# Semaphore assignment for the PLE gate-weight loads at the hand-over from the feed-forward stage to the final stage

A Trainium2 kernel in raw Bass, reviewed for correctness before it was run.

## The reference

~~~python
import jax, jax.numpy as jnp
from jax import lax
import numpy as np
import math
D_MODEL = 1024
BATCH = 1
SEQ = 1024
DEPTH = 2
N_META = 16
N_MIXERS = 2
N_CONV_LAYERS = (DEPTH + 1) // 2
N_GLA_LAYERS = DEPTH // 2
DN_ALPHA = (2 * DEPTH) ** 0.25
DN_BETA = (8 * DEPTH) ** -0.25
LN_EPS = 1e-5
RMS_EPS = 1e-6
CONV_CH = D_MODEL
CONV_TAPS = 31
CONV_IN = 3 * CONV_CH
GLA_HEADS = 4
GLA_DK = D_MODEL // 2
GLA_DV = D_MODEL
GLA_HK = GLA_DK // GLA_HEADS
GLA_HV = GLA_DV // GLA_HEADS
GLA_GATE_RANK = 16
GLA_TAU = 16.0
GLA_CHUNK = 64
GLA_IN = 2 * GLA_DK + 2 * GLA_DV + GLA_GATE_RANK
def layer_norm(x, g, b):
    xf = x.astype(jnp.float32)
    mu = jnp.mean(xf, axis=-1, keepdims=True)
    xc = xf - mu
    var = jnp.mean(xc * xc, axis=-1, keepdims=True)
    y = xc * lax.rsqrt(var + LN_EPS) * g.astype(jnp.float32) + b.astype(jnp.float32)
    return y.astype(x.dtype)
def conformer_mixer(h, w_in, b_in, w_dw, b_dw, norm_g, norm_b, w_out, b_out):
    u = h @ w_in + b_in
    a, ga, z = jnp.split(u, 3, axis=-1)
    glu = a * jax.nn.sigmoid(ga)
    c = lax.conv_general_dilated(
        glu, w_dw[:, None, :].astype(glu.dtype), window_strides=(1,),
        padding=[(CONV_TAPS - 1, 0)], dimension_numbers=('NWC', 'WIO', 'NWC'),
        feature_group_count=CONV_CH) + b_dw
    c = jax.nn.silu(layer_norm(c, norm_g, norm_b))
    return (c * jax.nn.silu(z)) @ w_out + b_out
def _gla_chunk_step(S, inp):
    qc, kc, vc, gc = inp
    bc = jnp.cumsum(gc, axis=1)
    o_inter = jnp.einsum('bthd,bhde->bthe', qc * jnp.exp(bc), S)
    causal = jnp.tril(jnp.ones((GLA_CHUNK, GLA_CHUNK), dtype=bool))
    diff = bc[:, :, None] - bc[:, None, :]
    decay = jnp.exp(jnp.where(causal[None, :, :, None, None], diff, -jnp.inf))
    att = jnp.einsum('bthd,bshd,btshd->bhts', qc, kc, decay)
    o_intra = jnp.einsum('bhts,bshe->bthe', att, vc)
    b_last = bc[:, -1]
    S_new = jnp.exp(b_last)[..., None] * S + jnp.einsum(
        'bshd,bshe->bhde', kc * jnp.exp(b_last[:, None] - bc), vc)
    return S_new, o_inter + o_intra
def gla_mixer(h, w_in, w_a2, b_a, norm_g, w_out):
    B, L, _ = h.shape
    u = h @ w_in
    q, k, v, r, a1 = jnp.split(
        u, [GLA_DK, 2 * GLA_DK, 2 * GLA_DK + GLA_DV, 2 * GLA_DK + 2 * GLA_DV], axis=-1)
    glog = jax.nn.log_sigmoid((a1 @ w_a2 + b_a).astype(jnp.float32)) / GLA_TAU
    pad = GLA_CHUNK - N_META
    n_chunks = (L + pad) // GLA_CHUNK
    def prep(t, hd):
        t = jnp.pad(t.astype(jnp.float32), ((0, 0), (pad, 0), (0, 0)))
        return t.reshape(B, n_chunks, GLA_CHUNK, GLA_HEADS, hd).transpose(1, 0, 2, 3, 4)
    qs = prep(q, GLA_HK) * (GLA_HK ** -0.5)
    ks = prep(k, GLA_HK)
    vs = prep(v, GLA_HV)
    gs = prep(glog, GLA_HK)
    S0 = jnp.zeros((B, GLA_HEADS, GLA_HK, GLA_HV), jnp.float32)
    _, o = lax.scan(_gla_chunk_step, S0, (qs, ks, vs, gs))
    o = o.transpose(1, 0, 2, 3, 4).reshape(B, n_chunks * GLA_CHUNK, GLA_HEADS, GLA_HV)[:, pad:]
    o = o * lax.rsqrt(jnp.mean(o * o, axis=-1, keepdims=True) + RMS_EPS) * norm_g.astype(jnp.float32)
    o = o.reshape(B, L, GLA_DV).astype(h.dtype)
    return (o * jax.nn.silu(r)) @ w_out
def first_inputs(seed: int = 0) -> dict:
    key = jax.random.key(seed)
    ks = jax.random.split(key, 20)
    nrm = jax.random.normal
    f32 = jnp.float32
    Lc, Lg = N_CONV_LAYERS, N_GLA_LAYERS
    return {
        "x": nrm(ks[0], (BATCH, SEQ, D_MODEL), f32),
        "meta": nrm(ks[1], (N_META, D_MODEL), f32),
        "conv_w_in": nrm(ks[2], (Lc, D_MODEL, CONV_IN), f32) * D_MODEL ** -0.5,
        "conv_b_in": nrm(ks[3], (Lc, CONV_IN), f32) * 0.02,
        "conv_w_dw": nrm(ks[4], (Lc, CONV_TAPS, CONV_CH), f32) * CONV_TAPS ** -0.5,
        "conv_b_dw": nrm(ks[5], (Lc, CONV_CH), f32) * 0.02,
        "conv_norm_g": 1.0 + 0.02 * nrm(ks[6], (Lc, CONV_CH), f32),
        "conv_norm_b": nrm(ks[7], (Lc, CONV_CH), f32) * 0.02,
        "conv_w_out": nrm(ks[8], (Lc, CONV_CH, D_MODEL), f32) * (CONV_CH ** -0.5 * DN_BETA),
        "conv_b_out": nrm(ks[9], (Lc, D_MODEL), f32) * 0.02,
        "gla_w_in": nrm(ks[10], (Lg, D_MODEL, GLA_IN), f32) * D_MODEL ** -0.5,
        "gla_w_a2": nrm(ks[11], (Lg, GLA_GATE_RANK, GLA_DK), f32) * GLA_GATE_RANK ** -0.5,
        "gla_b_a": nrm(ks[12], (Lg, GLA_DK), f32) * 0.02,
        "gla_norm_g": 1.0 + 0.02 * nrm(ks[13], (Lg, GLA_HV), f32),
        "gla_w_out": nrm(ks[14], (Lg, GLA_DV, D_MODEL), f32) * (GLA_DV ** -0.5 * DN_BETA),
        "post_ln_g": 1.0 + 0.02 * nrm(ks[15], (DEPTH, D_MODEL), f32),
        "post_ln_b": nrm(ks[16], (DEPTH, D_MODEL), f32) * 0.02,
    }
def first_block(x, meta, conv_w_in, conv_b_in, conv_w_dw, conv_b_dw, conv_norm_g, conv_norm_b,
              conv_w_out, conv_b_out, gla_w_in, gla_w_a2, gla_b_a, gla_norm_g, gla_w_out,
              post_ln_g, post_ln_b):
    B = x.shape[0]
    h = jnp.concatenate(
        [jnp.broadcast_to(meta[None].astype(x.dtype), (B, N_META, D_MODEL)), x], axis=1)
    for i in range(DEPTH):
        j = i // N_MIXERS
        if i % N_MIXERS == 0:
            y = conformer_mixer(h, conv_w_in[j], conv_b_in[j], conv_w_dw[j], conv_b_dw[j],
                                conv_norm_g[j], conv_norm_b[j], conv_w_out[j], conv_b_out[j])
        else:
            y = gla_mixer(h, gla_w_in[j], gla_w_a2[j], gla_b_a[j], gla_norm_g[j], gla_w_out[j])
        h = layer_norm(DN_ALPHA * h + y, post_ln_g[i], post_ln_b[i])
    return h[:, N_META:]
DEPTH_2 = 1
D_PLE = 256
D_MIX = D_MODEL
ATTN_HEADS = 8
HEAD_DIM = 64
D_ATTN = ATTN_HEADS * HEAD_DIM
POOL_WINDOWS = (2, 4, 8, 16)
POOL_GROUPS = len(POOL_WINDOWS)
D_POOL = D_MIX - D_ATTN
POOL_CH = D_POOL // POOL_GROUPS
D_IN = 3 * D_ATTN + ATTN_HEADS + D_POOL
D_FF = int(math.ceil(8 * D_MODEL / 3 / 256) * 256)
Q_BLOCK = 128
def rms_norm(x, g):
    xf = x.astype(jnp.float32)
    y = xf * lax.rsqrt(jnp.mean(xf * xf, axis=-1, keepdims=True) + RMS_EPS)
    return (y * g.astype(jnp.float32)).astype(x.dtype)
def forgetting_attention(q, k, v, log_f):
    b, s, h, dh = q.shape
    scale = 1.0 / math.sqrt(dh)
    c = jnp.cumsum(log_f, axis=1).transpose(0, 2, 1)
    nb = s // Q_BLOCK
    qb = q.reshape(b, nb, Q_BLOCK, h, dh).transpose(1, 0, 2, 3, 4)
    cb = c.reshape(b, h, nb, Q_BLOCK).transpose(2, 0, 1, 3)
    starts = jnp.arange(nb, dtype=jnp.int32) * Q_BLOCK
    kpos = jnp.arange(s, dtype=jnp.int32)
    def one_block(args):
        q_i, c_i, s0 = args
        scores = jnp.einsum('bqhd,bkhd->bhqk', q_i, k).astype(jnp.float32) * scale
        scores = scores + c_i[:, :, :, None] - c[:, :, None, :]
        qpos = s0 + jnp.arange(Q_BLOCK, dtype=jnp.int32)
        causal = kpos[None, :] <= qpos[:, None]
        scores = jnp.where(causal, scores, -jnp.inf)
        probs = jax.nn.softmax(scores, axis=-1).astype(v.dtype)
        return jnp.einsum('bhqk,bkhd->bqhd', probs, v)
    out = lax.map(one_block, (qb, cb, starts))
    return out.transpose(1, 0, 2, 3, 4).reshape(b, s, h * dh)
def multiscale_pool(u, w_pool, pool_scale):
    b, s, _ = u.shape
    uf = u.astype(jnp.float32)
    cs = jnp.cumsum(uf, axis=1)
    pos = jnp.arange(s, dtype=jnp.int32)
    outs = []
    for g, w in enumerate(POOL_WINDOWS):
        lo, hi = g * POOL_CH, (g + 1) * POOL_CH
        cs_g = cs[:, :, lo:hi]
        cs_shift = jnp.pad(cs_g, ((0, 0), (w, 0), (0, 0)))[:, :s]
        count = jnp.minimum(pos + 1, w).astype(jnp.float32)[None, :, None]
        outs.append((cs_g - cs_shift) / count - uf[:, :, lo:hi])
    y = jnp.stack(outs, axis=2).astype(u.dtype)
    y = jnp.einsum('bsgc,gcd->bsgd', y, w_pool).reshape(b, s, D_POOL)
    return y * pool_scale
def second_inputs(seed: int = 0) -> dict:
    key = jax.random.key(seed)
    ks = jax.random.split(key, 24)
    f32 = jnp.float32
    def nrm(k, shape, fan_in):
        return jax.random.normal(k, shape, f32) * (fan_in ** -0.5)
    def gain(k, shape):
        return 1.0 + 0.05 * jax.random.normal(k, shape, f32)
    return {
        "x": jax.random.normal(ks[0], (BATCH, SEQ, D_MODEL), f32),
        "p": jax.random.normal(ks[1], (DEPTH_2, BATCH, SEQ, D_PLE), f32),
        "g_mix_pre": gain(ks[2], (DEPTH_2, D_MODEL)),
        "w_in": nrm(ks[3], (DEPTH_2, D_MODEL, D_IN), D_MODEL),
        "b_forget": jax.random.uniform(ks[4], (DEPTH_2, ATTN_HEADS), f32, 1.0, 4.0),
        "g_attn_grp": gain(ks[5], (DEPTH_2, D_ATTN)),
        "g_pool_grp": gain(ks[6], (DEPTH_2, D_POOL)),
        "w_pool": nrm(ks[7], (DEPTH_2, POOL_GROUPS, POOL_CH, POOL_CH), POOL_CH),
        "pool_scale": 1.0 + 0.1 * jax.random.normal(ks[8], (DEPTH_2, D_POOL), f32),
        "w_out": nrm(ks[9], (DEPTH_2, D_MIX, D_MODEL), D_MIX),
        "g_mix_post": gain(ks[10], (DEPTH_2, D_MODEL)),
        "g_ffn_pre": gain(ks[11], (DEPTH_2, D_MODEL)),
        "w_ffn_gate": nrm(ks[12], (DEPTH_2, D_MODEL, D_FF), D_MODEL),
        "w_ffn_up": nrm(ks[13], (DEPTH_2, D_MODEL, D_FF), D_MODEL),
        "w_ffn_down": nrm(ks[14], (DEPTH_2, D_FF, D_MODEL), D_FF),
        "g_ffn_post": gain(ks[15], (DEPTH_2, D_MODEL)),
        "w_ple_proj": nrm(ks[16], (DEPTH_2, D_PLE, D_MODEL), D_PLE),
        "g_ple": gain(ks[17], (DEPTH_2, D_MODEL)),
        "w_ple_gate": nrm(ks[18], (DEPTH_2, D_MODEL, D_MODEL), D_MODEL),
    }
def second_block(x, p, g_mix_pre, w_in, b_forget, g_attn_grp, g_pool_grp, w_pool, pool_scale,
              w_out, g_mix_post, g_ffn_pre, w_ffn_gate, w_ffn_up, w_ffn_down, g_ffn_post,
              w_ple_proj, g_ple, w_ple_gate):
    b, s, _ = x.shape
    h = x
    for i in range(DEPTH_2):
        hn = rms_norm(h, g_mix_pre[i])
        z = hn @ w_in[i]
        o = 0
        q = z[..., o:o + D_ATTN].reshape(b, s, ATTN_HEADS, HEAD_DIM); o += D_ATTN
        k = z[..., o:o + D_ATTN].reshape(b, s, ATTN_HEADS, HEAD_DIM); o += D_ATTN
        v = z[..., o:o + D_ATTN].reshape(b, s, ATTN_HEADS, HEAD_DIM); o += D_ATTN
        f_logit = z[..., o:o + ATTN_HEADS]; o += ATTN_HEADS
        u = z[..., o:o + D_POOL]
        log_f = jax.nn.log_sigmoid(f_logit.astype(jnp.float32) + b_forget[i].astype(jnp.float32))
        a = forgetting_attention(q, k, v, log_f)
        m = multiscale_pool(u, w_pool[i], pool_scale[i])
        mix = jnp.concatenate([rms_norm(a, g_attn_grp[i]), rms_norm(m, g_pool_grp[i])], axis=-1)
        h = h + rms_norm(mix @ w_out[i], g_mix_post[i])
        hn = rms_norm(h, g_ffn_pre[i])
        ff = (jax.nn.silu(hn @ w_ffn_gate[i]) * (hn @ w_ffn_up[i])) @ w_ffn_down[i]
        h = h + rms_norm(ff, g_ffn_post[i])
        e = rms_norm(p[i] @ w_ple_proj[i], g_ple[i])
        h = h + jax.nn.sigmoid(h @ w_ple_gate[i]) * e
    return h
def setup_inputs(seed=0):
    out = dict(first_inputs(seed))
    for name, value in second_inputs(seed + 1).items():
        if name != "x":
            out[name + "_2"] = value
    return out
def reference(
    x, meta, conv_w_in, conv_b_in, conv_w_dw, conv_b_dw, conv_norm_g, conv_norm_b, conv_w_out,
    conv_b_out, gla_w_in, gla_w_a2, gla_b_a, gla_norm_g, gla_w_out, post_ln_g, post_ln_b, p_2,
    g_mix_pre_2, w_in_2, b_forget_2, g_attn_grp_2, g_pool_grp_2, w_pool_2, pool_scale_2,
    w_out_2, g_mix_post_2, g_ffn_pre_2, w_ffn_gate_2, w_ffn_up_2, w_ffn_down_2, g_ffn_post_2,
    w_ple_proj_2, g_ple_2, w_ple_gate_2,
):
    x = first_block(
        x, meta, conv_w_in, conv_b_in, conv_w_dw, conv_b_dw, conv_norm_g, conv_norm_b,
        conv_w_out, conv_b_out, gla_w_in, gla_w_a2, gla_b_a, gla_norm_g, gla_w_out, post_ln_g,
        post_ln_b,
    )
    return second_block(
        x, p_2, g_mix_pre_2, w_in_2, b_forget_2, g_attn_grp_2, g_pool_grp_2, w_pool_2,
        pool_scale_2, w_out_2, g_mix_post_2, g_ffn_pre_2, w_ffn_gate_2, w_ffn_up_2,
        w_ffn_down_2, g_ffn_post_2, w_ple_proj_2, g_ple_2, w_ple_gate_2,
    )
_drawn_inputs = setup_inputs
def setup_inputs(seed=0):
    import zlib
    import numpy as np
    out = dict(_drawn_inputs(seed))
    spreads = {}
    factors = {'conv_b_in': 8.0,
     'conv_b_dw': 8.0,
     'conv_norm_g': 8.0,
     'conv_norm_b': 8.0,
     'gla_b_a': 8.0,
     'gla_norm_g': 25.161,
     'g_ple_2': 3.591,
     'conv_b_out': 2.79}
    for name, (base, spread) in spreads.items():
        noise = np.random.default_rng([zlib.crc32(name.encode()), seed]).standard_normal(out[name].shape)
        drawn = base * np.exp(spread * noise) if base else spread * noise
        out[name] = __import__('jax').numpy.asarray(drawn.astype(out[name].dtype))
    for name, factor in factors.items():
        out[name] = (out[name] * factor).astype(out[name].dtype)
    return out
~~~

## The kernel before

This version failed with a semaphore race:

~~~text
SemaphoreRace: Activation (I-12677) waits for semaphore $110 matrix_in >= 32, which can be met by SP (I-577) (incremented it to 32) and also by SP (I-583) (incremented it to 48): on hardware the wait may pass after either.
~~~

Parts that the change does not touch are left out, as marked.

~~~python
from contextlib import ExitStack
import concourse.bass as bass
from concourse import mybir
ALU = mybir.AluOpType
ACT = mybir.ActivationFunctionType
F32 = mybir.dt.float32
F32R = mybir.dt.float32r
I32 = mybir.dt.int32
P = 128
D = 1024
SEQ = 1024
META = 16
T = META + SEQ
KT = D // P
NX = SEQ // P
HALF = 512
TAPS = 31
SIDE_TAPS = 7
PAD = TAPS - 1
ALPHA = 4 ** 0.25
LN_EPS = 1e-5
RMS_EPS = 1e-6
UNIT = 256
GH, GK, GV = 4, 128, 256
TAU = 16.0
RANK = 16
LEVELS = 7
AH, AD = 8, 64
FPAIRS = 22
MASKED = 1e30
BIG = 3e38
TILES = [(0, META)] + [(META + P * j, P) for j in range(NX)]
# ... lines 33 to 35 left out
U_CONV, U_CO, U_GQK, U_GV, U_GR, U_AQK, U_AU, U_AV, U_FFN, U_END = 0, 12, 16, 20, 24, 32, 36, 38, 40, 42
U_R, U_GO = (U_GR, U_GR + 1, U_GR + 2, U_GR + 4), (U_GR + 3, U_GR + 5, U_GR + 6, U_GR + 7)
U_Z = (U_CO + 1, U_CO + 3, U_GQK, U_GQK + 1, U_GO[0], U_GO[1], U_GO[3])
U_F = (U_FFN, U_FFN + 1)
# ... lines 40 to 49 left out
def hybrid_block(nc, I, out):
    ctx = ExitStack()
    with ctx:
# ... lines 53 to 55 left out
        def sem(name):
            return ctx.enter_context(nc.semaphore(name))
# ... lines 58 to 61 left out
        SLOT = 2 * KT * UNIT * 4
# ... lines 63 to 67 left out
        NV = TAPS + 6
# ... lines 69 to 78 left out
        SLOTS = [S0, S0 + SLOT, S0 + 2 * SLOT, Z0, Z0 + SLOT, W0]
# ... lines 80 to 92 left out
        CO_SLOTS = (0, 1, 2, 5)
# ... lines 94 to 116 left out
        GO_SLOTS = (3, 4, 2, 0)
# ... lines 118 to 159 left out
        SUM_AT = {1: S0 + 2 * SLOT, 2: B0 + 16384, 3: B0, 4: S0 + SLOT}
        sum_h = {n: at(f"sum{n}_h", [P, 4, HALF], o, F32R) for n, o in SUM_AT.items()}
        sum_l = {n: at(f"sum{n}_l", [P, 4, HALF], o + 8192, F32R) for n, o in SUM_AT.items()}
        sum_f = {n: at(f"sum{n}_f", [P, 4, HALF], o + 8192) for n, o in SUM_AT.items()}
        ple_raw = [at("ple_raw0", [P, 4, D], B0 + 16384), at("ple_raw1", [P, 4, D], S0 + 2 * SLOT)]
        ple_h = [at("ple_h0", [P, 4, D], B0, F32R), at("ple_h1", [P, 4, D], S0 + SLOT, F32R)]
        ple_l = [at("ple_l0", [P, 4, D], B0 + 16384, F32R), at("ple_l1", [P, 4, D], S0 + 2 * SLOT, F32R)]
# ... lines 167 to 177 left out
        PS = ctx.enter_context(nc.psum_tensor("PS", [P, 8, 512], F32))
# ... lines 179 to 182 left out
        h1_rows = nc.dram_tensor("h1_rows", (SEQ, D), F32, kind="Internal").ap()
        h2_rows = nc.dram_tensor("h2_rows", (SEQ, D), F32, kind="Internal").ap()
        h3_rows = nc.dram_tensor("h3_rows", (SEQ, D), F32, kind="Internal").ap()
        cum_rows = nc.dram_tensor("cum_rows", (AH, SEQ), F32, kind="Internal").ap()
# ... lines 187 to 199 left out
        Y5, Y7, Y9 = 9, 17, 25
        matrix_in, gain_in = sem("matrix_in"), sem("gain_in")
        matrix_hi, matrix_lo = sem("matrix_hi"), sem("matrix_lo")
        M9 = 4
        W9 = 16
        G5, G6, G7, G9 = 48, 96, 160, 192
        rows_in, rows_out = [sem(f"rows_in{s}") for s in range(3)], [sem(f"rows_out{s}") for s in range(3)]
        ROWS5, ROWS7, ROWS9 = 48, 112, 176
        H1_OUT, H2_OUT, H3_OUT, OUT = [32, 48, 48], [32, 48], [96, 112], [160, 176]
        dve_own, act_own, pool_own = Chain(sem("dve_own")), Chain(sem("act_own")), Chain(sem("pool_own"))
        raw_z_ready, raw_f_ready = sem("raw_z_ready"), sem("raw_f_ready")
        def raw_of(u):
            if u in U_Z:
                return raw_z, raw_z_ready, U_Z
            if u in U_F:
                return raw_f, raw_f_ready, U_F
            return raw, raw_ready, [v for v in range(U_END) if v not in U_Z + U_F]
        def load_rows(sp, u, w, q):
# ... lines 218 to 354 left out
        FIRST = (5, 7, 8)
# ... lines 356 to 370 left out
        VEC_TAPS = TAPS - SIDE_TAPS
        N_SIDE = KT * SIDE_TAPS
        TAP_LAG = 9
# ... lines 374 to 568 left out
        QK_SLOTS = (4, 1, 0, 1)
        h1_done = sem("h1_done")
        STATS, MEAN, VAR, STD, RSTD = stat[:, 0:12], stat[:, 12:13], stat[:, 13:14], stat[:, 14:15], stat[:, 15:16]
# ... lines 572 to 687 left out
        NV_TILES = len(TILES)
# ... lines 689 to 792 left out
        EARLY = 2 * NX
        META_AT = 3 * NV_TILES
        SS_O = stat[:, 20:52]
        GROUPS = [range(0, 4), range(4, LEVELS)]
        ARGS = [arg_a, arg_b]
        PAIR_BANK = [1, 6]
# ... lines 799 to 828 left out
        R_STEPS = 3 * KT
        R_FIRST, R_BEFORE, R_BETWEEN = 6, 8, 2
# ... lines 831 to 1071 left out
        BETWEEN = {0: [(U_GO[0], GO_SLOTS[0])], 2: [(U_R[3], 1)], 4: [(U_GO[1], GO_SLOTS[1])],
# ... lines 1073 to 1259 left out
        B_F = stat[0:AH, 76:77]
        N_QK = 8
        FIRST_SCORES = 10
# ... lines 1263 to 1354 left out
        SPREAD, POOLED, SUMMED = 1, 2, 3
        SPREAD_LEFT, SQUARED, SS_LEFT = 1, 2, 3
        SUMS, ATTN_LEFT, POOL_LEFT = 1, 2, 3
        def of_turn(turn, part):
            return 3 * turn + part
        LAST_SUM = of_turn(NX, 1)
# ... lines 1361 to 1363 left out
        W_SCALED = 4 + KT
        MIX_STD, MIX_RSTD = [LAST_SUM, LAST_SUM + 2], [of_turn(NX, 0) + 1, of_turn(NX, 0) + 2]
        W_HIGH_AT = {10: 0, 11: 1, 13: 2, 17: 3, 21: 4, 25: 5, 29: 6}
        W_LOW_AT = {28: 0, 32: 1, 36: 2, 44: 3}
        X_LOW_AT = {8 * t + 24: t for t in range(5)}
        FILL_AT = range(20, 32)
        STEPS = NX * AH
        PAIRS = STEPS // 2
        SPLIT = STEPS - AH
        PER = AH // 2
# ... lines 1374 to 1400 left out
        ROW_TERMS = [(e, k, m) for e in range(2) for k in range(4 * e, 4 * e + 4) for m in range(3)]
# ... lines 1402 to 1618 left out
        def attn_pool(pool):
# ... lines 1620 to 1649 left out
            for s in range(AH, STEPS):
# ... lines 1651 to 1654 left out
                if turn == 1:
                    if h == 0:
                        pool.wait_ge(matrix_in, 16)
                        pool.wait_ge(gain_in, G6 + 64)
                    w = mo_raw[:, h, :]
# ... lines 1660 to 1680 left out
        def mix_out_sync(sp):
            sp.wait_ge(v6_tile, 2 * NX)
            sp.wait_ge(prob_turned, 2)
            sp.dma_start(mo_raw[:], I["w_out_2"][0].rearrange("(k p) n -> p k n", p=P)).then_inc(matrix_in, 16)
            sp.wait_ge(pv_done, STEPS)
            for s in range(2):
# ... lines 1687 to 1777 left out
                if j in (1, 3):
                    act.wait_ge(w_low, NX)
                    unit_high(act, U_FFN + j // 2, j // 2)
            high(NX - 2)
            high(NX - 1)
        def mix_out_vector(dve):
            def inverses(first, end):
                dve.wait_ge(tail_act, MIX_STD[end - NX + 1])
                nc.vector.reciprocal(mix_ss[:, first:end, :], mix_ss[:, first:end, :]).then_inc(tail_dve, 1)
            inverses(0, NX - 1)
            dve.wait_ge(gain_in, G7 + 32)
            def low(j):
                cols = block_cols(row_of(j))
                dve.wait_ge(part_hi, N7 + j + 1)
                nc.vector.tensor_tensor(xl7[:, :, cols], blocks(6), xh7[:, :, cols].bitcast(F32), ALU.subtract)\
                    .then_inc(part_lo, 1)
            for j in range(NX):
                y = scaled7[j % 2]
                dve.wait_ge(dense_done, Y7 + j + 1)
                dve.wait_ge(attn_half_left, j + 1)
                dve.wait_ge(tail_dve, MIX_RSTD[j == NX - 1])
                nc.vector.scalar_tensor_tensor(out=y[:], in0=banks(half_bank(j, 1), 2), scalar=mix_ss[:, j, 1:2], in1=y[:],
                                               op0=ALU.mult, op1=ALU.add).then_inc(dense_left, 1)
                dve.wait_ge(y7_std, j + 1)
                dve_own.step(dve, nc.vector.reciprocal(stat[:, 2:3], stat[:, 1:2]))
                dve_own.step(dve, nc.vector.scalar_tensor_tensor(out=y[:], in0=y[:], scalar=stat[:, 2:3], in1=gain7[0][:],
                                                                 op0=ALU.mult, op1=ALU.mult))
                x = rows7[j % 2]
                dve.wait_ge(rows_in[j % 2], ROWS7 + 16 * (j // 2 + 1))
                nc.vector.tensor_tensor(x[:], x[:], y[:], ALU.add).then_inc(h3_done, 1)
                if j >= 2:
                    low(j - 2)
                dve.wait_ge(h3_std, j + 1)
                dve_own.step(dve, nc.vector.reciprocal(stat[:, 18:19], stat[:, 17:18]))
                nc.vector.scalar_tensor_tensor(out=normed7[j % 2][:], in0=rows7[j % 2][:], scalar=stat[:, 18:19],
                                               in1=gain7[1][:], op0=ALU.mult, op1=ALU.mult).then_inc(n7_done, 1)
                if j == 1:
                    inverses(NX - 1, NX)
            low(NX - 2)
            low(NX - 1)
        def mix_out_pool(pool):
            for j in (1, 3):
                unit_low(pool, U_FFN + j // 2, j // 2)
        (silu_done, combined, ff_hi, ff_lo, dn_tile, dn_left, sum_made) = (
            sem(s) for s in ("silu_done", "combined", "ff_hi", "ff_lo", "dn_tile", "dn_left", "sum_made"))
        HALVES = 2 * NX
        OPS0, PROD0, SILU0, COMB0, TERM0 = U_FFN + 2, 4, 2, 2, sum(2 * g + 4 for g in range(4)) + NX
        DN0 = NX
        OP_SLOT = (0, 1, 2, 3, 4, 0, 1)
        def ring(o):
            n = OP_SLOT[o]
            if n == 4:
                return ring4[0][:], ring4[1][:]
            return tuple(x[:, n, HALF:].rearrange("p (k n) -> p k n", k=4) for x in (xh7, xl7))
        B11, B12, B21, B22 = (raw[:, 4 * k:4 * k + 4, n * P:(n + 1) * P] for k in range(2) for n in range(2))
        OP_AT = (B11, B11, B21, B11, B12, B22, B21)
        def act_part(k, n):
            return tuple(x[:, 4 * k:4 * k + 4, n * HALF:(n + 1) * HALF] for x in (xh7, xl7))
        ACT_OF = (lambda: act_part(0, 0), lambda: (sum_h[2], sum_l[2]), lambda: act_part(1, 0), lambda: (sum_h[1], sum_l[1]),
                  lambda: (sum_h[3], sum_l[3]), lambda: (sum_h[4], sum_l[4]), lambda: act_part(1, 1))
        OP_BANK = (0, 1, 0, 2, 3, 4, 5)
        def dn_place(n, by_rows=False):
            return divmod(n, 2) if by_rows else (n % NX, n // NX)
        def op_ready(i, o):
            return i * 7 + (OPS0 + o + 1)
        def prod_done(i, o):
            return i * 7 + (PROD0 + o + 1)
        def silu_at(i, n):
            return i * 3 + (SILU0 + n)
        def comb_at(i, n):
            return i * 9 + (COMB0 + n)
        def ffn_sync(sp):
            def load_pair(q):
                for n, name in enumerate(("w_ffn_gate_2", "w_ffn_up_2")):
                    sp.dma_start(raw[:, :, n * P:(n + 1) * P], I[name][0][:, q * P:(q + 1) * P].rearrange("(k p) n -> p k n", p=P))\
                        .then_inc(raw_ready, 16)
            def load_down(q):
                sp.dma_start(dn_raw[:], I["w_ffn_down_2"][0][q * P:(q + 1) * P, :]).then_inc(raw_f_ready, 16)
            sp.wait_ge(dense_done, Y7 + NX)
            load_pair(2)
            sp.wait_ge(ff_tile, 2)
            load_down(0)
            for q in range(1, FPAIRS):
                sp.wait_ge(w_low, DN0 + 2 * q)
                load_down(q)
                if 2 <= q < FPAIRS - 1:
                    sp.wait_ge(unit_ready, op_ready(q - 2, 6))
                    load_pair(q + 1)
        RAW0 = raw_count(U_AV + 1)
        DN_RAW0 = 32
        def pair_raw(i):
            return i * 32 + (RAW0 + 32)
        def down_raw(i):
            return i * 16 + (DN_RAW0 + 48)
        def ffn_pool(pool):
            def term(i, n, out, a, b, op):
                nc.gpsimd.tensor_tensor(out, a, b, op).then_inc(pool_own.sem, 1)
            def term_at(i, n):
                return i * 4 + (TERM0 + n)
            def low(i, o):
                pool.wait_ge(unit_hi, op_ready(i, o))
                hi, lo = ring(o)
                nc.gpsimd.tensor_tensor(lo, OP_AT[o], hi.bitcast(F32), ALU.subtract).then_inc(unit_ready, 1)
            def down_low(count, half):
                pool.wait_ge(w_high, count)
                cols = slice(half * HALF, (half + 1) * HALF)
                nc.gpsimd.tensor_tensor(dnl[:, cols], dn_raw[:, cols], dnh[:, cols].bitcast(F32), ALU.subtract).then_inc(w_low, 1)
            def first_operands(i):
                pool.wait_ge(raw_ready, pair_raw(i))
                term(i, 1, B12, B22, B12, ALU.subtract)
                low(i, 0)
                pool.wait_ge(pool_own.sem, term_at(i, 1))
                pool.wait_ge(unit_ready, op_ready(i, 0))
                term(i, 2, B11, B12, B11, ALU.add)
                pool.wait_ge(pool_own.sem, term_at(i, 2))
                low(i, 1)
            def body(i, last=False):
                low(i, 2)
                pool.wait_ge(unit_ready, op_ready(i, 2))
                term(i, 3, B21, B21, B11, ALU.subtract)
                pool.wait_ge(pool_own.sem, term_at(i, 3))
                term(i, 4, B11, B22, B11, ALU.subtract)
                pool.wait_ge(pool_own.sem, term_at(i, 4))
                for o in range(3, 7):
                    low(i, o)
                down_low(i * 2 + (DN0 + 5), 0)
                if not last:
                    first_operands(i + 1)
                down_low(i * 2 + (DN0 + 6), 1)
            down_low(DN0 + 1, 0)
            down_low(DN0 + 2, 1)
            first_operands(0)
            down_low(DN0 + 3, 0)
            down_low(DN0 + 4, 1)
            body(0)
            with pool.Fori(0, FPAIRS - 4) as r:
                body(r + 1)
            body(FPAIRS - 3, True)
            for q in range(4):
                ple_low(pool, nc.gpsimd, q).then_inc(matrix_lo, 1)
        def ffn_tensor(pe):
            def classic(slot, t, bank):
                channel_tile(wh[slot], wl[slot], t, CHUNKS2, bank, (xh7, xl7)).then_inc(ff_tile, 1)
            def down(p, n, by_rows=False):
                j, half = dn_place(n, by_rows)
                pe.wait_ge(w_low, p * 2 + (DN0 + half + 1))
                pe.wait_ge(ff_lo, p * 2 + (1 + j // 4))
                pe.wait_ge(dn_left, p * HALVES + (n + 1))
                cols, rows = slice(half * HALF, (half + 1) * HALF), slice(j * P, (j + 1) * P)
                products([(ffh[:, rows], ffl[:, rows], dnh[:, cols], dnl[:, cols])], [(0, HALF)],
                         lambda c, cn: PS[:, 6 + n % 2, :]).then_inc(dn_tile, 1)
            def half_product(o, part):
                (sh, sl), (mh, ml) = ring(o), ACT_OF[o]()
                for k in range(2 * part, 2 * part + 2):
                    for m, (s, x) in enumerate(((sh, mh), (sh, ml), (sl, mh))):
                        ins = nc.tensor.matmul(PS[:, OP_BANK[o], :], s[:, k, :], x[:, k, :], start=k == 0 and m == 0,
                                               stop=k == 3 and m == 2)
                return ins
            def body(i, first=False):
                n = 0
                for o, (before, behind) in enumerate(((0, 1), (1, 1), (1, 2), (1, 2), (2, 0), (1, 1), (2, 1))):
                    pe.wait_ge(unit_ready, op_ready(i, o))
                    if o == 2:
                        pe.wait_ge(silu_done, silu_at(i, 1))
                    elif not first:
                        pe.wait_ge(combined, comb_at(i - 1, {0: 1, 1: 2, 3: 4, 4: 5, 5: 6, 6: 8}[o]))
                    if first and o in (1, 3, 4, 5):
                        pe.wait_ge(matrix_lo, {1: 3, 3: 3, 4: 3, 5: 4}[o])
                    half_product(o, 0)
                    for _ in range(before):
                        down(i + 1, n)
                        n += 1
                    half_product(o, 1).then_inc(ff_tile, 1)
                    for _ in range(behind):
                        down(i + 1, n)
                        n += 1
            pe.wait_ge(unit_ready, U_FFN + 2)
            classic(1, 0, 4)
            pe.wait_ge(silu_done, 1)
            classic(1, 1, 0)
            for n in range(HALVES):
                down(0, n)
            pe.wait_ge(combined, 2)
            pe.wait_ge(silu_done, 2)
            body(0, True)
            with pe.Fori(0, FPAIRS - 4) as r:
                body(r + 1)
            body(FPAIRS - 3)
            turn_p(pe)
            for n in range(HALVES):
                down(FPAIRS - 1, n, True)
        A_, B_, C_, D_ = (scratch[:, n, :] for n in range(4))
        def pair_part(q):
            return scratch[:].rearrange("p (c e) n -> p e c n", e=2)[:, 1 - q]
        def ffn_scalar(act):
            def sum_high(n, count):
                act.wait_ge(sum_made, count)
                nc.scalar.copy(sum_h[n][:], sum_f[n][:]).then_inc(matrix_hi, 1)
            def high(i, o):
                nc.scalar.copy(ring(o)[0], OP_AT[o]).then_inc(unit_hi, 1)
            def down_high(p, half):
                act.wait_ge(raw_f_ready, p * 16 + (DN_RAW0 + 16))
                cols = slice(half * HALF, (half + 1) * HALF)
                nc.scalar.copy(dnh[:, cols], dn_raw[:, cols]).then_inc(w_high, 1)
            def ff_high(p, half, src, need):
                act.wait_ge(combined, need)
                act.wait_ge(dn_tile, p * HALVES)
                nc.scalar.copy(ffh[:, half * HALF:(half + 1) * HALF], src).then_inc(ff_hi, 1)
            def body(i, last=False):
                act.wait_ge(ff_tile, prod_done(i, 0))
                act.wait_ge(ff_lo, i * 2 + 3)
                nc.scalar.copy(A_, PS[:, 0, :]).then_inc(silu_done, 1)
                high(i, 2)
                if isinstance(i, int) and i == 0:
                    sum_high(4, 4)
                act.wait_ge(pool_own.sem, i * 4 + (TERM0 + 4))
                for o in range(3, 7):
                    if o == 6:
                        act.wait_ge(ff_tile, prod_done(i, 1))
                    high(i, o)
                act.wait_ge(combined, comb_at(i, 1))
                nc.scalar.activation(D_, D_, ACT.Silu).then_inc(silu_done, 1)
                act.wait_ge(dn_tile, i * HALVES + (HALVES + NX))
                down_high(i + 2, 0)
                if last:
                    ple_high(act, 0)
                else:
                    act.wait_ge(raw_ready, pair_raw(i + 1))
                    act.wait_ge(ff_tile, prod_done(i, 5))
                    high(i + 1, 0)
                ff_high(i + 2, 0, A_, comb_at(i, 7))
                if not last:
                    act.wait_ge(pool_own.sem, i * 4 + (TERM0 + 6))
                    act.wait_ge(ff_tile, prod_done(i, 6))
                    high(i + 1, 1)
                act.wait_ge(combined, comb_at(i, 8))
                nc.scalar.activation(B_, B_, ACT.Silu).then_inc(silu_done, 1)
                ff_high(i + 2, 1, C_, comb_at(i, 9))
                down_high(i + 2, 1)
            sum_high(1, 1)
            sum_high(3, 2)
            for t in range(2):
                act.wait_ge(ff_tile, t + 1)
                nc.scalar.activation(pair_part(t), PS[:, 2 * t:2 * t + 2, :], ACT.Silu).then_inc(silu_done, 1)
            for half in range(2):
                down_high(0, half)
            sum_high(2, 3)
            act.wait_ge(combined, 1)
            nc.scalar.copy(ffh[:].rearrange("p (c n) -> p c n", c=2), pair_part(0)).then_inc(ff_hi, 2)
            act.wait_ge(raw_ready, pair_raw(0))
            act.wait_ge(ff_tile, PROD0)
            act.wait_ge(matrix_lo, 2)
            high(0, 0)
            act.wait_ge(pool_own.sem, TERM0 + 2)
            high(0, 1)
            act.wait_ge(dn_tile, NX)
            down_high(1, 0)
            ff_high(1, 0, A_, COMB0)
            ff_high(1, 1, C_, COMB0)
            down_high(1, 1)
            body(0)
            with act.Fori(0, FPAIRS - 4) as r:
                body(r + 1)
            body(FPAIRS - 3, True)
            ple_high(act, 1)
        def ple_high(act, n):
            act.wait_ge(matrix_in, W9 + 16 * (n + 1))
            act.wait_ge(ff_tile, prod_done(FPAIRS - 3, 4 + n))
            for q in range(2):
                rows = slice(2 * q, 2 * q + 2)
                nc.scalar.copy(ple_h[n][:, rows, :], ple_raw[n][:, rows, :]).then_inc(matrix_hi, 1)
        def ple_low(eng, ops, q):
            eng.wait_ge(matrix_hi, M9 + q + 1)
            n, rows = q // 2, slice(2 * (q % 2), 2 * (q % 2) + 2)
            return ops.tensor_tensor(ple_l[n][:, rows, :], ple_raw[n][:, rows, :], ple_h[n][:, rows, :].bitcast(F32), ALU.subtract)
        def ffn_vector(dve):
            nc.vector.memset(stat[:, 88:89], 0.0).then_inc(dn_left, 2)
            def sum_begin(n, x, y, op):
                nc.vector.tensor_tensor(sum_f[n][:], x[0], y[0].bitcast(F32), op).then_inc(sum_made, 1)
            def sum_rest(n, count, x, y, op):
                dve.wait_ge(matrix_hi, count)
                f = sum_f[n][:]
                dve_own.step(dve, nc.vector.tensor_tensor(f, f, sum_h[n][:].bitcast(F32), ALU.subtract))
                dve_own.step(dve, nc.vector.tensor_tensor(f, f, x[1], ALU.add))
                nc.vector.tensor_tensor(sum_l[n][:], f, y[1].bitcast(F32), op).then_inc(matrix_lo, 1)
            def f32(x):
                return tuple(a.bitcast(F32) for a in x)
            def of_sum(n):
                return sum_h[n][:], sum_l[n][:]
            def product(t):
                dve.wait_ge(ff_tile, t + 3)
                dve.wait_ge(silu_done, t + 1)
                x = pair_part(t)
                nc.vector.tensor_tensor(x, x, PS[:, 4 * (1 - t):4 * (1 - t) + 2, :], ALU.mult).then_inc(combined, 1)
            def add_down(p, first, last, by_rows=False):
                for n in range(first, last):
                    j, half = dn_place(n, by_rows)
                    dve.wait_ge(dn_tile, p * HALVES + (n + 1))
                    x = ff_acc[:, j, half * HALF:(half + 1) * HALF]
                    if isinstance(p, int) and p == 0:
                        ins = nc.vector.tensor_copy(x, PS[:, 6 + n % 2, :])
                    else:
                        ins = nc.vector.tensor_tensor(x, x, PS[:, 6 + n % 2, :], ALU.add)
                    ins.then_inc(dn_left, 1)
            def combine(i, n, out, x, y, op=ALU.add):
                nc.vector.tensor_tensor(out, x, y, op).then_inc(combined, 1)
            def ff_low(p, half, src):
                dve.wait_ge(ff_hi, p * 2 + (half + 1))
                cols = slice(half * HALF, (half + 1) * HALF)
                nc.vector.tensor_tensor(ffl[:, cols], src, ffh[:, cols].bitcast(F32), ALU.subtract).then_inc(ff_lo, 1)
            def body(i):
                first = isinstance(i, int) and i == 0
                p = i + 1
                if first:
                    sum_begin(4, f32(act_part(1, 0)), of_sum(2), ALU.subtract)
                add_down(p, 0, 4)
                dve.wait_ge(silu_done, silu_at(i, 1))
                dve.wait_ge(ff_tile, prod_done(i, 2))
                combine(i, 1, D_, A_, PS[:, 0, :])
                combine(i, 2, A_, A_, PS[:, 1, :])
                if first:
                    sum_rest(4, 4, f32(act_part(1, 0)), of_sum(2), ALU.subtract)
                add_down(p, 4, 11)
                dve.wait_ge(ff_tile, prod_done(i, 4))
                dve.wait_ge(combined, comb_at(i, 2))
                combine(i, 3, B_, A_, PS[:, 3, :])
                combine(i, 4, A_, A_, PS[:, 2, :])
                dve.wait_ge(combined, comb_at(i, 4))
                combine(i, 5, C_, A_, PS[:, 3, :])
                add_down(p, 11, 13)
                dve.wait_ge(ff_tile, prod_done(i, 5))
                dve.wait_ge(combined, comb_at(i, 5))
                combine(i, 6, A_, A_, PS[:, 4, :])
                dve.wait_ge(silu_done, silu_at(i, 2))
                dve.wait_ge(combined, comb_at(i, 6))
                combine(i, 7, A_, A_, D_, ALU.mult)
                add_down(p, 13, HALVES)
                dve.wait_ge(ff_tile, prod_done(i, 6))
                combine(i, 8, B_, B_, PS[:, 5, :])
                ff_low(i + 2, 0, A_)
                dve.wait_ge(silu_done, silu_at(i, 3))
                combine(i, 9, C_, C_, B_, ALU.mult)
                dve.wait_ge(combined, comb_at(i, 9))
                ff_low(i + 2, 1, C_)
            x21, x22, x11 = f32(act_part(0, 1)), act_part(1, 1), act_part(0, 0)
            sum_begin(1, x21, x22, ALU.add)
            sum_begin(3, f32(x11), act_part(0, 1), ALU.subtract)
            sum_rest(1, 1, x21, x22, ALU.add)
            sum_rest(3, 2, f32(x11), act_part(0, 1), ALU.subtract)
            for s in range(2):
                dve.wait_ge(rows_out[s], H3_OUT[s] + 64)
            dve.wait_ge(unit_ready, U_FFN + 2)
            dve.wait_ge(matrix_lo, 1)
            sum_begin(2, f32(of_sum(1)), x11, ALU.subtract)
            product(0)
            sum_rest(2, 3, f32(of_sum(1)), x11, ALU.subtract)
            dve.wait_ge(ff_hi, 2)
            nc.vector.tensor_tensor(ffl[:].rearrange("p (c n) -> p c n", c=2), pair_part(0),
                                    ffh[:].rearrange("p (c n) -> p c n", c=2).bitcast(F32), ALU.subtract).then_inc(ff_lo, 2)
            product(1)
            add_down(0, 0, HALVES)
            ff_low(1, 0, A_)
            ff_low(1, 1, C_)
            dve.wait_ge(matrix_lo, 3)
            body(0)
            with dve.Fori(0, FPAIRS - 4) as r:
                body(r + 1)
            body(FPAIRS - 3)
            add_down(FPAIRS - 1, 0, HALVES, True)
        p_in = sem("p_in")
        (p_turned, p_ready, ff_std, ff_n, h4_done, h4_turned, act9_hi, act9_lo) = (
            sem(s) for s in ("p_turned", "p_ready", "ff_std", "ff_n", "h4_done", "h4_turned", "act9_hi", "act9_lo"))
        (e_done, e_std, e_n, gated9, out_ready) = (
            sem(s) for s in ("e_done", "e_std", "e_n", "gated9", "out_ready"))
        def final_sync(sp):
            last = FPAIRS - 3
            w_gate = I["w_ple_gate_2"][0].rearrange("(h k p) n -> h p k n", p=P, h=2)
            sp.wait_ge(ff_tile, prod_done(last, 1))
            sp.dma_start(ple_raw[0][:], w_gate[0]).then_inc(matrix_in, 16)
            sp.wait_ge(ff_tile, prod_done(last, 2))
            sp.dma_start(p_stage[:, :, 0:2 * P], I["p_2"][0, 0].rearrange("(j p) n -> p j n", p=P)).then_inc(p_in, 16)
            sp.wait_ge(unit_ready, op_ready(last, 6))
            sp.dma_start(w_ple_proj[:], I["w_ple_proj_2"][0].rearrange("(k p) n -> p k n", p=P)).then_inc(gain_in, 16)
            sp.wait_ge(ff_tile, prod_done(last, 3))
            sp.dma_start(ple_raw[1][:], w_gate[1]).then_inc(matrix_in, 16)
            sp.wait_ge(ff_tile, prod_done(last, 6))
            for s, name in enumerate(("g_ffn_post_2", "g_ple_2")):
                sp.dma_start(gain9[s][:], bcast_row(I[name][0], D)).then_inc(gain_in, 16)
            for s in range(2):
                sp.dma_start(rows9[s][:], row_tile(h3_rows, s)).then_inc(rows_in[s], 16)
            for j in range(NX):
                s = j % 2
                if j + 2 < NX:
                    sp.wait_ge(h4_done, j + 1)
                    sp.dma_start(rows9[s][:], row_tile(h3_rows, j + 2)).then_inc(rows_in[s], 16)
                sp.wait_ge(out_ready, j + 1)
                sp.dma_start(row_tile(out[0], j), out_row[s][:]).then_inc(rows_out[s], 16)
            for s in range(2):
                sp.wait_ge(rows_out[s], OUT[s] + 64)
        def turn_p(pe):
            pe.wait_ge(p_in, 16)
            pe.wait_ge(combined, comb_at(FPAIRS - 3, 5))
            for k in range(2):
                for j in range(NX):
                    last = nc.tensor.transpose(PS[:, 2 * k + j // 4, (j % 4) * P:(j % 4 + 1) * P], p_stage[:, j, k * P:(k + 1) * P],
                                               ident[:])
            last.then_inc(p_turned, 1)
        def final_tensor(pe):
            def embed(j):
                after(pe, e_n, j)
                for k in range(2):
                    for half in range(2):
                        last = nc.tensor.matmul(PS[:, 6 + half, :], p_t[:, k, j * P:(j + 1) * P],
                                                w_ple_proj[:, k, half * HALF:(half + 1) * HALF], start=k == 0, stop=k == 1)
                last.then_inc(e_done, 1)
            def turn(j):
                pe.wait_ge(h4_done, j + 1)
                after(pe, act9_lo, j)
                turn_row(ff_acc[:, j, :], P, 4).then_inc(h4_turned, 1)
            pe.wait_ge(gain_in, G9 + 48)
            pe.wait_ge(p_ready, 1)
            pe.wait_ge(dn_left, 2 + FPAIRS * HALVES)
            embed(0)
            turn(0)
            pe.wait_ge(matrix_lo, M9 + 4)
            pe.wait_ge(act9_hi, 1)
            dense_stage(lambda k: act9h[0][:, k, :], lambda k: ple_h[k // 4][:, k % 4, :], 0, first=True)
            dense_stage(lambda k: act9h[0][:, k, :], lambda k: ple_l[k // 4][:, k % 4, :], 0)
            turn(1)
            pe.wait_ge(act9_lo, 1)
            dense_stage(lambda k: act9l[0][:, k, :], lambda k: ple_h[k // 4][:, k % 4, :], 0, last=True).then_inc(dense_done, 1)
            embed(1)
            for j in range(1, NX):
                if j + 1 < NX:
                    turn(j + 1)
                pe.wait_ge(act9_lo, j + 1)
                after(pe, dense_left, j - 1, Y9)
                s = j % 2
                dense_split(lambda k: (act9h[s][:, k, :], act9l[s][:, k, :]), lambda k: (ple_h[k // 4][:, k % 4, :], ple_l[k // 4][:, k % 4, :]), 2 * s)\
                    .then_inc(dense_done, 1)
                if j + 1 < NX:
                    embed(j + 1)
        def final_scalar(act):
            act.wait_ge(p_turned, 1)
            act.wait_ge(ff_lo, 2 * FPAIRS)
            nc.scalar.copy(p_t[:].rearrange("p k t -> p (k t)"), banks(0, 4)).then_inc(p_ready, 1)
            act.wait_ge(matrix_lo, M9 + 4)
            def ff_norm(j):
                act.wait_ge(dn_left, 2 + (FPAIRS - 1) * HALVES + 2 * j + 2)
                after(act, ff_n, j)
                act_own.step(act, nc.scalar.activation(sq9[:], ff_acc[:, j, :], ACT.Square, accum_out=stat[:, 0:1]))
                nc.scalar.activation(stat[:, 1:2], stat[:, 0:1], ACT.Sqrt, scale=1 / D, bias=RMS_EPS).then_inc(ff_std, 1)
            def high(j):
                act.wait_ge(h4_turned, j + 1)
                after(act, dense_done, j - 1, Y9)
                nc.scalar.copy(act9h[j % 2][:], blocks(4)).then_inc(act9_hi, 1)
            def embed_norm(j):
                act.wait_ge(e_done, j + 1)
                act_own.step(act, nc.scalar.activation(sq9e[:], banks(6, 2), ACT.Square, accum_out=stat[:, 3:4]))
                after(act, e_n, j)
                nc.scalar.activation(stat[:, 4:5], stat[:, 3:4], ACT.Sqrt, scale=1 / D, bias=RMS_EPS).then_inc(e_std, 1)
            ff_norm(0)
            embed_norm(0)
            ff_norm(1)
            high(0)
            for j in range(NX):
                if j + 2 < NX:
                    ff_norm(j + 2)
                if j + 1 < NX:
                    high(j + 1)
                act.wait_ge(dense_done, Y9 + j + 1)
# ... lines 2249 to 2361 left out
_INS = ['x', 'meta', 'conv_w_in', 'conv_b_in', 'conv_w_dw', 'conv_b_dw', 'conv_norm_g', 'conv_norm_b', 'conv_w_out',
# ... lines 2363 to 2366 left out
def kernel(**inputs):
# ... lines 2368 to 2373 left out
    for name in _INS:
        a = _np.ascontiguousarray(inputs[name])
        arrays[f"in_{name}_dram"] = a
        aps[name] = nc.dram_tensor(f"in_{name}_dram", a.shape, _mybir.dt.from_np(a.dtype), kind="ExternalInput").ap()
    out = nc.dram_tensor("out_0_dram", (1, SEQ, D), F32, kind="ExternalOutput").ap()
# ... lines 2379 to 2382 left out
~~~

## The change

The two halves of `w_ple_gate_2` were both counted on `matrix_in`, so the Activation wait for the first half could also be met by the second half's load. The change counts the first half on `raw_f_ready`, continuing the sequence of the down-projection loads, and leaves the second half alone on `matrix_in`. `ple_high` then waits on a different semaphore for each half, with a threshold that only that half completes. The unused helper `down_raw` is removed.

~~~diff
--- before.py
+++ after.py
@@ -1866,10 +1866,8 @@
         RAW0 = raw_count(U_AV + 1)
         DN_RAW0 = 32
         def pair_raw(i):
             return i * 32 + (RAW0 + 32)
-        def down_raw(i):
-            return i * 16 + (DN_RAW0 + 48)
         def ffn_pool(pool):
             def term(i, n, out, a, b, op):
                 nc.gpsimd.tensor_tensor(out, a, b, op).then_inc(pool_own.sem, 1)
             def term_at(i, n):
@@ -2040,9 +2038,12 @@
                 body(r + 1)
             body(FPAIRS - 3, True)
             ple_high(act, 1)
         def ple_high(act, n):
-            act.wait_ge(matrix_in, W9 + 16 * (n + 1))
+            if n == 0:
+                act.wait_ge(raw_f_ready, DN_RAW0 + 16 * (FPAIRS + 1))
+            else:
+                act.wait_ge(matrix_in, W9 + 16)
             act.wait_ge(ff_tile, prod_done(FPAIRS - 3, 4 + n))
             for q in range(2):
                 rows = slice(2 * q, 2 * q + 2)
                 nc.scalar.copy(ple_h[n][:, rows, :], ple_raw[n][:, rows, :]).then_inc(matrix_hi, 1)
@@ -2152,9 +2153,9 @@
         def final_sync(sp):
             last = FPAIRS - 3
             w_gate = I["w_ple_gate_2"][0].rearrange("(h k p) n -> h p k n", p=P, h=2)
             sp.wait_ge(ff_tile, prod_done(last, 1))
-            sp.dma_start(ple_raw[0][:], w_gate[0]).then_inc(matrix_in, 16)
+            sp.dma_start(ple_raw[0][:], w_gate[0]).then_inc(raw_f_ready, 16)
             sp.wait_ge(ff_tile, prod_done(last, 2))
             sp.dma_start(p_stage[:, :, 0:2 * P], I["p_2"][0, 0].rearrange("(j p) n -> p j n", p=P)).then_inc(p_in, 16)
             sp.wait_ge(unit_ready, op_ready(last, 6))
             sp.dma_start(w_ple_proj[:], I["w_ple_proj_2"][0].rearrange("(k p) n -> p k n", p=P)).then_inc(gain_in, 16)
~~~

## The check

The check is the build for the chip, then a run in the instruction-level simulator with its race detector on. The run must end, and the outputs must be finite and agree with the reference within bounds. The ways it can end:

A. it passes
B. a data race: two accesses to the same memory (SBUF, PSUM or DRAM) that nothing orders, a PSUM bank conflict among them
C. a semaphore race: a wait that different increments can meet, or an increment or clear that is not ordered with a wait and can change what the wait sees
D. deadlock or hang: instructions wait on each other for ever, whether the build finds the cycle, the simulator stops, or the run times out
E. NaN or inf turns up in an output or on the way
F. wrong values: finite, but they differ from the reference by more than the check allows
G. a read of memory that was never written or still holds another tile's data, or an access out of bounds
H. the build refuses the kernel: no space, an operand or instruction that the hardware rules do not allow, or a check of the builder such as low-precision accumulation
I. the chip stops the program with an error

## The review, before the run

**Counts on `matrix_in`.** `mo_raw` raises it to 16 and `ple_raw[1]` to 32. `ple_high(act, 1)` waits for `W9 + 16` = 32, which only the second load can complete. The Pool wait `pool.wait_ge(matrix_in, 16)` lies a whole stage earlier. The new second increment follows `ff_tile >= prod_done(last, 3)`, which depends on the mixed output that Pool's scaled weights feed. The reported race is closed.

**Counts on `raw_f_ready`.** `DN_RAW0` is 32 for the two `U_F` units. `load_down(0..21)` adds 22 × 16, giving 384. The gate half then makes 400, and `DN_RAW0 + 16 * (FPAIRS + 1)` = 32 + 368 = 400. The threshold is right and reachable, so there is no deadlock from the count.

**Earlier waits on `raw_f_ready`.** `down_high(p, half)` waits for `p * 16 + 48`. For p up to 20 the next increment comes from `load_down(p + 1)`, which SP holds behind `sp.wait_ge(w_low, DN0 + 2 * q)`. With q = p + 1, that needs both low halves of p, hence both high copies of p, hence both of Activation's waits. Each such wait can be met by one load only.

**The last down load (least trust).** For p = 21 the wait is 21 × 16 + 48 = 384. The next increment is now the `ple_raw[0]` load, to 400, and no `w_low` wait guards it. SP's order is:

- `w_low >= 50`, then `load_down(21)`.
- `sp.wait_ge(ff_tile, prod_done(last, 1))`, then the gate load with `.then_inc(raw_f_ready, 16)`.

SP never waits for `load_down(21)` to land. The product behind `prod_done(19, 1)` does not depend on it either. PE needs `op_ready(19, 1)`, which Pool reaches in `first_operands(19)` during trip 18. The `down(20, n)` tiles issued by then need only `w_low` 49.

**Where Activation's wait stands.** In `body(19, True)`, Activation waits for `prod_done(19, 1)` itself before `high(19, 6)`. It then waits for `comb_at(19, 1)`, and then for `dn_tile >= 19 * 16 + 24`, the eighth down tile of pair 20. From PE's before/behind pairs, the tiles issued after products 0, 1 and 2 number 1, 3 and 6. One more stands inside product 3, so the eighth comes after `prod_done(19, 3)`. Only then does `down_high(21, 0)` wait for `raw_f_ready >= 384`.

The gate load may therefore be issued two products before that wait is reached. Nothing orders its increment behind the wait. Both DMAs can be in flight on one semaphore, and the 384 threshold can be met by `load_down(21)` or with the gate load's increments. The Trainium skill's DMA page says that engine completions of a second DMA in flight on one semaphore can fill the count for the first. `dn_raw` could then be read before it has landed.

This is the same form as the reported race: two SP loads on one semaphore, with the later one not held behind the wait on the earlier. Sharing the SP queue did not excuse the pair reported on `matrix_in`, so it should not excuse this one.

**Second half.** `down_high(21, 1)` repeats the 384 wait after `ple_high(act, 0)` has waited for 400. Activation has passed both thresholds by then, so it adds nothing new.

**Unchanged and found safe.**

- Buffer placement of `ple_raw[0]`, its SP guard and the `ff_tile` guard `prod_done(19, 4 + n)` in `ple_high` are as before.
- `matrix_hi` and `matrix_lo` counts are unchanged: `ple_low` still sees `M9 + q + 1`.
- No visible code calls the removed `down_raw`.
- No shape, dtype, PSUM bank or arithmetic changes.
- `gain_in` and `p_in` are untouched.

Chances: A 5%, B 2%, C 90%, D 1%, E 0.3%, F 0.7%, G 0.5%, H 0.3%, I 0.2%.

Forecast: C

## The result

The version failed with a semaphore race.

~~~text
SemaphoreRace: Activation (I-12675) waits for semaphore $124 raw_f_ready >= 384, which can be met by SP (I-575) (incremented it to 384) and also by SP (I-577) (incremented it to 400): on hardware the wait may pass after either.
~~~

## The repair

A later version passed the same check. Against the failing version:

~~~diff
--- before.py
+++ after.py
@@ -2148,18 +2148,19 @@
         p_in = sem("p_in")
         (p_turned, p_ready, ff_std, ff_n, h4_done, h4_turned, act9_hi, act9_lo) = (
             sem(s) for s in ("p_turned", "p_ready", "ff_std", "ff_n", "h4_done", "h4_turned", "act9_hi", "act9_lo"))
         (e_done, e_std, e_n, gated9, out_ready) = (
             sem(s) for s in ("e_done", "e_std", "e_n", "gated9", "out_ready"))
         def final_sync(sp):
             last = FPAIRS - 3
             w_gate = I["w_ple_gate_2"][0].rearrange("(h k p) n -> h p k n", p=P, h=2)
             sp.wait_ge(ff_tile, prod_done(last, 1))
+            sp.wait_ge(raw_f_ready, DN_RAW0 + 16 * FPAIRS)
             sp.dma_start(ple_raw[0][:], w_gate[0]).then_inc(raw_f_ready, 16)
             sp.wait_ge(ff_tile, prod_done(last, 2))
             sp.dma_start(p_stage[:, :, 0:2 * P], I["p_2"][0, 0].rearrange("(j p) n -> p j n", p=P)).then_inc(p_in, 16)
             sp.wait_ge(unit_ready, op_ready(last, 6))
             sp.dma_start(w_ple_proj[:], I["w_ple_proj_2"][0].rearrange("(k p) n -> p k n", p=P)).then_inc(gain_in, 16)
             sp.wait_ge(ff_tile, prod_done(last, 3))
             sp.dma_start(ple_raw[1][:], w_gate[1]).then_inc(matrix_in, 16)
             sp.wait_ge(ff_tile, prod_done(last, 6))
             for s, name in enumerate(("g_ffn_post_2", "g_ple_2")):
~~~

## Why

The fault is one semaphore shared by two DMAs that can both be in flight. The change moved the first gate half onto `raw_f_ready`: `sp.dma_start(ple_raw[0][:], w_gate[0]).then_inc(raw_f_ready, 16)`. The load just before it on SP also counts there: `load_down(21)`, through `.then_inc(raw_f_ready, 16)`.

The arithmetic matches the message. `DN_RAW0` is 32, and 22 down loads bring the semaphore to 384. The gate half brings it to 400. `down_high(21, half)` waits for 21 × 16 + 48 = 384, so both loads can carry the count to or past that threshold.

The instruction numbers agree with this reading, if they follow code order:

- On SP, I-575 is `load_down(21)`, I-576 the wait on `prod_done(last, 1)`, and I-577 the gate load.
- Counting on through `final_sync` puts `ple_raw[1]` at I-583, which is the number the earlier `matrix_in` message gave.
- On Activation, the earlier message put `ple_high`'s first wait at I-12677. Two numbers back is the wait in `down_high(21, 0)`, with its copy in between.

The order of events is as follows. SP waits for `w_low >= 50` and issues `load_down(21)`. It then waits only for `ff_tile >= prod_done(19, 1)`. That product depends on nothing in pair 21's down weights, so the gate load can be issued while `load_down(21)` is still in flight.

Activation reaches its 384 wait later than that product. It first waits for `dn_tile >= 328`, the eighth down tile of pair 20. PE issues that tile after product 3 of trip 19. So nothing makes the wait pass before the second load counts, and nothing makes the first load land before the second counts.

Every earlier down load had a guard. For q from 1 on, `sp.wait_ge(w_low, DN0 + 2 * q)` holds `load_down(q)` until both halves of the previous down weights have been copied and split. That puts it behind Activation's waits on the previous load. The gate load was appended to this sequence without an equivalent guard.

The repair is one line: `sp.wait_ge(raw_f_ready, DN_RAW0 + 16 * FPAIRS)`, which is 32 + 352 = 384, placed before the gate load. SP now issues that load only once the last down load has raised the semaphore to its full count. The value 384 is then always reached by `load_down(21)` alone. If Activation's wait passes late, after 400, the down weights have still landed.

This is a cure and not only a way to quiet the check, because an increment from the gate load can no longer stand in for one from the down load. It adds no deadlock: SP waits for a DMA that it has already issued. The wait for 400 in `ple_high(act, 0)` stays valid, since only the gate load completes it.

The repair does not order the gate increment behind Activation's wait. The passing run shows that the checker does not require that here; order between the two increments was enough.

The removal of `down_raw` has no part in the fault. The move of the second half to a `matrix_in` threshold of 32 has none either, and the version that passed keeps it.

The evidence does not settle whether the two loads really overlapped in the simulated run, since the message speaks of what may happen. A semaphore of its own for the gate half, if one were free, should also remove the fault; not run.

## On a chip

Yes, it could do harm: if the gate load's increments from fast engines made up for a missing one of `load_down(21)`, Activation could copy part of `dn_raw` before it landed, and the result would then be silently wrong. The DMA page of the Trainium skill reports this effect on trn2 for two DMAs in flight on one semaphore. How likely it is here, with a down load issued well before the wait, is not shown.

## The review in hindsight

The review was right. The deciding step was to count the final threshold, 384, against the next increment, 400, and then look for a guard: "SP never waits for `load_down(21)` to land." That is the wait the repair adds. Checking that every earlier trip is covered by `w_low` isolated the last one.

One point was left open. "Nothing orders its increment behind the wait" and "the later one not held behind the wait on the earlier" are true, but could be read to mean that the later increment must come after Activation's wait. The repair leaves that order open and orders only the gate load behind the completion of the down load. Either order removes the ambiguity, and the review named both missing orders without saying that one would do.

## What to carry to other kernels

When a DMA is moved to another semaphore, check the waits already on that semaphore as well as the new one, above all the last threshold before the appended increment. For each threshold, check whether the next increment is issued after every wait on it has passed or, failing that, after the earlier DMA's full count has arrived. The second order says nothing about buffers: a DMA that overwrites the earlier one's buffer must also come after the reads of it. Issue order on one queue gives neither. A guard inside a loop need not cover a load added after the loop.
